# A change to a kernel

A Trainium2 kernel in raw Bass. Each change is traced through the code before it is run; then its result is given, and at the end why.

## The inputs

From the reference program:

~~~python
D_MODEL = 1024
BATCH = 1
SEQ = 256
DEPTH = 1
MIX_WIDTH = D_MODEL
ATT_HEADS = 8
ATT_HEAD_DIM = 64
ATT_W = ATT_HEADS * ATT_HEAD_DIM
ROPE_DIM = ATT_HEAD_DIM // 4
ROPE_THETA = 500000.0
MOBA_BLOCK = 256
MOBA_TOPK = 3
Q_BLOCK = 64
MLSTM_HEADS = 4
MLSTM_QK_DIM = 64
MLSTM_V_DIM = 128
ML_QK_W = MLSTM_HEADS * MLSTM_QK_DIM
ML_V_W = MLSTM_HEADS * MLSTM_V_DIM
MLSTM_CHUNK = 64
D_FF = 4 * D_MODEL
EPS = 1e-6
IN_SPLITS = (ATT_W, ATT_W, ATT_W, ML_QK_W, ML_QK_W, ML_V_W, ML_V_W, MLSTM_HEADS, MLSTM_HEADS)
IN_WIDTH = 3 * ATT_W + 2 * ML_QK_W + 2 * ML_V_W + 2 * MLSTM_HEADS
DEPTH_2 = 2
ATTN_HEADS = 4
HEAD_DIM = 64
ATTN_W = ATTN_HEADS * 2 * HEAD_DIM
ROT_DIM = HEAD_DIM // 4
Q_BLOCK_2 = 128
CONV_W = 512
CONV_K = 31
D_FF_2 = ((int(math.ceil(8 * D_MODEL / 3)) + 255) // 256) * 256
N_BRANCH = 2
Q_OFF = 0
K_OFF = Q_OFF + ATTN_W
V_OFF = K_OFF + ATTN_W
C_OFF = V_OFF + ATTN_W
G_OFF = C_OFF + 2 * CONV_W
N_IN = G_OFF + N_BRANCH * D_MODEL
N_MOD = 6
def setup_inputs(seed=0):
    out = dict(first_inputs(seed))
    for name, value in second_inputs(seed + 1).items():
        if name != "x":
            out[name + "_2"] = value
    return out
def setup_inputs(seed=0):
    import zlib
    import numpy as np
    out = dict(_drawn_inputs(seed))
    spreads = {}
    factors = {'b_igate': 28.357,
     'g_mlstm_out': 3.505,
     'g_mix_post': 3.405,
     'g_mlp_pre': 4.018,
     'g_mlp_post': 4.231,
     'ada_b_2': 3.423,
     'norm1_g_2': 8.0,
     'lambda_q1_2': 6.925,
     'lambda_k1_2': 5.012,
     'subln_g_2': 38.71,
     'dw_conv_b_2': 25.402,
     'conv_ln_g_2': 45.947,
     'conv_ln_b_2': 43.769,
     'norm2_g_2': 8.0,
     'final_g_2': 32.152,
     'lambda_q2_2': 2.698}
    for name, (base, spread) in spreads.items():
        noise = np.random.default_rng([zlib.crc32(name.encode()), seed]).standard_normal(out[name].shape)
        drawn = base * np.exp(spread * noise) if base else spread * noise
        out[name] = __import__('jax').numpy.asarray(drawn.astype(out[name].dtype))
    for name, factor in factors.items():
        out[name] = (out[name] * factor).astype(out[name].dtype)
    return out
~~~

## The kernel

This version passes the check below. Parts that the changes do not touch are left out, as marked.

~~~python
from contextlib import ExitStack
import numpy as np
import concourse.bass as bass
from concourse import mybir
F32 = mybir.dt.float32
F32R = mybir.dt.float32r
I32 = mybir.dt.int32
ALU = mybir.AluOpType
ACT = mybir.ActivationFunctionType
AX = mybir.AxisListType
P = 128
S = 256
TT = S // P
D = 1024
KD = D // P
GF = 512
GT = GF // P
CK = 4
RING = 3
LEAD = 2
EPS = 1e-6
EPS_SUB = 1e-5
QK = 64
# ... lines 24 to 29 stand in the diff
TAPS = 31
WARM = 4
MH = 4
F0 = 32
LAYERS = 2
MODS = 48
ADA_W = D
ADA_T = ADA_W // P
ADA_GROUPS = MODS // ADA_T
ADA_RING = 3
ADA_P = KD
LAMBDA_INIT = [0.8 - 0.6 * float(np.exp(-0.3 * l)) for l in range(LAYERS)]
MAGIC = 1.5 * 2.0 ** 23
TWO_PI = (6.28125, 0.0019350051879882812, 3.0199157663446332e-07)
# ... lines 44 to 50 stand in the diff
    i = np.arange(P)
    c[:, C_ID:C_ID + P] = np.eye(P)
    half = QK // 8
    freq = 500000.0 ** (-np.arange(0, 2 * half, 2, dtype=np.float32) / np.float32(2 * half))
    for p in range(P):
        d = p % QK
        if d < half:
            c[p + half, C_ROT + p] = -1.0
        elif d < 2 * half:
            c[p - half, C_ROT + p] = 1.0
        if d < 2 * half:
            c[p, C_FREQ] = freq[d % half]
    c[:, C_ONE:C_ONE + P] = 1.0
# ... lines 64 to 73 stand in the diff
        self.n = {}
    def __call__(self, name, by=1):
        self.n[name] = self.n.get(name, 0) + by
        return self.n[name]
    def seen(self, name):
        return self.n.get(name, 0)
class Own:
    def __init__(self, eng, sem, steps):
        self.eng, self.sem, self.steps, self.n, self.last = eng, sem, steps, Tally(), None
    def __call__(self, ins, name=None, value=None):
# ... lines 84 to 87 left out
    def settle(self):
        self.eng.wait_ge(self.sem(self.last[0]), self.last[1])
def plan(t):
    chunks, groups = [], {}
    def group(name, w, cols, tiles, start=0):
        _, ids = groups.setdefault(name, (len(groups), []))
        for k in range(start, tiles, CK):
            nk = min(CK, tiles - k)
# ... lines 96 to 127 left out
def two_blocks(nc, t, consts, out):
    chunks, groups = plan(t)
# ... lines 130 to 147 left out
    for l in range(LAYERS):
        srcs += [(("norm1", l), t["norm1_g_2"][l], KD), (("norm2", l), t["norm2_g_2"][l], KD), (("subln", l), t["subln_g_2"][l], 1),
                 (("convb", l), t["dw_conv_b_2"][l], GT), (("lng", l), t["conv_ln_g_2"][l], GT), (("lnb", l), t["conv_ln_b_2"][l], GT)]
# ... lines 151 to 154 left out
    NMOD = LAYERS * MODS
    landed, count = [], [0] * RING
    for c, (nk, parts) in enumerate(chunks):
        count[c % RING] += 16 * len(parts)
        landed.append(count[c % RING])
    whole = [False] * NCH
    for name, (_, ids) in groups.items():
        for c in ids:
            whole[c] = len(name) == 3 and name[1] in ("attn", "conv")
    splits = list(np.cumsum([not w for w in whole]))
    with ExitStack() as ctx:
        def sb(name, shape, dt=F32, on=ctx):
            return on.enter_context(nc.sbuf_tensor(name, shape, dt))
        def ps(name, shape):
            return ctx.enter_context(nc.psum_tensor(name, shape, F32))
        sems = {}
        def sem(name):
# ... lines 172 to 177 stand in the diff
        raw = sb("raw", [P, RING, CK, GF])
        hi = sb("hi", [P, RING, CK, GF], F32R)
        lo = sb("lo", [P, RING, CK, GF], F32R)
        ada_raw = sb("ada_raw", [P, ADA_RING, ADA_W])
        ada_acc = sb("ada_acc", [P, 2, ADA_W])
        cst = sb("cst", [P, C_ALL])
        x = sb("x", [P, KD, S])
        act_hi = sb("act_hi", [P, KD, S], F32R)
        act_lo = sb("act_lo", [P, KD, S], F32R)
        hf = sb("hf", [P, 4, S])
        sq = sb("sq", [P, KD, S])
        rstd = sb("rstd", [P, 2, S])
# ... lines 190 to 193 left out
        convw = sb("convw", [P, LAYERS * GT, TAPS])
        ca = sb("ca", [P, 2, KD])
        cols = sb("cols", [P, 40])
        small = sb("small", [P, 24])
        nlam = sb("nlam", [P, LAYERS])
        mixA = ExitStack()
        qk1 = sb("qk1", [P, KD, S], on=mixA)
        v1 = sb("v1", [P, TT, GF], on=mixA)
        early = ExitStack()
        xin = sb("xin", [P, TT, D], on=early)
        early.close()
        mqk = sb("mqk", [P, 4, S], on=mixA)
        mv = sb("mv", [P, TT, GF], on=mixA)
        mo = sb("mo", [P, 4, S], on=mixA)
        wg = sb("wg", [P, KD, F0 + MH], on=mixA)
        att = ExitStack()
        att_hi = sb("att_hi", [P, 4, S], F32R, on=att)
        att_lo = sb("att_lo", [P, 4, S], F32R, on=att)
        att.close()
        hng = sb("hng", [P, KD, S], on=mixA)
        gbias = sb("gbias", [F0 + MH, 1], on=mixA)
        gate = sb("gate", [4, 8, S], on=mixA)
        acol = sb("acol", [P, TT, 4], on=mixA)
        start = ExitStack()
        rows = sb("rows", [P, P], on=start)
        adab = sb("adab", [P, P], on=start)
# ... lines 220 to 235 stand in the diff
        v2 = sb("v2", [P, TT, GF], on=mixB)
        gates = sb("gates", [P, 16, S], on=mixB)
        cu = sb("cu", [P, GT, S + TAPS - 1], on=mixB)
        cacc = sb("cacc", [P, GT, S], on=mixB)
        csq = sb("csq", [P, GT, S], on=mixB)
        on = sb("on", [P, GT, S], on=mixB)
# ... lines 242 to 247 left out
        outt = sb("outt", [P, TT, D], on=last)
# ... lines 249 to 252 left out
        ident = cst[:, C_ID:C_ID + P]
        rot = cst[:, C_ROT:C_ROT + P]
        ones = cst[:, C_ONE:C_ONE + P]
# ... lines 256 to 258 left out
        def banks(name):
            g = groups[name][0]
            return mm[:, 2 * (g % 2):2 * (g % 2) + 2, :]
        def tile_of(src, f):
            return src[:, f // 2, (f % 2) * S:(f % 2) * S + S]
# ... lines 264 to 277 stand in the diff
            sp.dma_start(cst[:, 0:C_ADD], consts[:, 0:C_ADD]).then_inc(sem("squares_loaded"), 16)
            for half in range(2):
                f = slice(half * D // 2, (half + 1) * D // 2)
                for tt in range(TT):
                    sp.dma_start(xin[:, tt, f], t["x"][0, tt * P:tt * P + P, f]).then_inc(sem(f"x_loaded{half}"), 16)
# ... lines 283 to 285 left out
            for c, (nk, parts) in enumerate(chunks):
# ... lines 287 to 293 left out
                if c >= RING:
                    if whole[c - RING]:
                        sp.wait_ge(sem("mm_done"), c - RING + 1)
                    else:
                        sp.wait_ge(sem("lo_done"), int(splits[c - RING]))
                if c == 2:
                    sp.dma_start(cst[:, C_ADD:], consts[:, C_ADD:]).then_inc(sem("const_loaded"), 16)
                for at, w, src in parts:
                    sp.dma_start(raw[:, c % RING, 0:nk, at:at + w], src).then_inc(sem(f"raw_loaded{c % RING}"), 16)
            for i in range(4):
                kh, tt = i // TT, i % TT
                sp.wait_ge(sem(f"out_ready{kh}"), tt + 1)
                f = slice(kh * GF, kh * GF + GF)
                sp.dma_start(out[0, tt * P:tt * P + P, f], outt[:, tt, f]).then_inc(sem("stored"), 16)
            sp.wait_ge(sem("stored"), 64)
        @block.tensor
        def _(pe):
            n = Tally()
            def bank(i):
                used = n.seen(f"bank{i}")
                n(f"bank{i}")
                if used:
                    pe.wait_ge(sem(f"bank{i}_free"), used)
                return pa if i == "a" else pv[i]
            def full(ins, i):
                ins.then_inc(sem(f"bank{i}_full"), 1)
                filled(i)
            def wait(name, by=1):
                pe.wait_ge(sem(name), n(name, by))
# ... lines 323 to 327 left out
            def tile_products(b0, slot, kk, k, tiles, acts, ends, which=range(3)):
                pairs = products(slot, acts)
                for f in tiles:
                    o = mm[:, b0 + f // 2, (f % 2) * S:(f % 2) * S + S]
                    fs = slice(f * P, f * P + P)
                    for i, (w, a) in enumerate(pairs):
                        if i in which:
                            ins = pe.matmul(o, w[:, kk, fs], a[:, k, :], start=(k == 0 and i == 0 and f % 2 == 0),
                                            stop=(ends and i == len(pairs) - 1), skip_group_check=True)
                return ins
            def begin(name, j):
                g, ids = groups[name]
                c = ids[j]
                if j == 0 and g >= 2:
                    pe.wait_ge(sem(f"group_free{g % 2}"), g // 2)
                if whole[c]:
                    pe.wait_ge(sem(f"raw_loaded{c % RING}"), landed[c])
                else:
                    pe.wait_ge(sem("lo_done"), int(splits[c]))
            def chunk(name, j, *acts, token_major=False, ready=None, per=1):
                g, ids = groups[name]
# ... lines 349 to 352 left out
                for kk in range(nk):
# ... lines 354 to 360 left out
                    if ready and k % per == 0:
                        wait(ready)
# ... lines 363 to 377 left out
                ins.then_inc(sem("mm_done"), 1)
# ... lines 379 to 408 left out
            def keep_warm():
                if n.seen("bank1"):
                    pe.wait_ge(sem("bank1_free"), n.seen("bank1"))
# ... lines 412 to 419 left out
            def scores(qk, u):
                b = bank(0)
                r = slice(QK * (u % 2), QK * (u % 2) + QK)
                q, k = qk[r, u // 2, :], qk[r, 4 + u // 2, :]
                pe.matmul(b[:, 0:P], q[:, 0:P], k[:, 0:P], start=True, stop=True)
                full(pe.matmul(b[:, P:3 * P], q[:, P:S], k, start=True, stop=True), 0)
            turned = []
            def turn(p):
                wait("probs_ready")
                b = bank(1)
                turned.append(n.seen("bank1"))
                for i in range(3):
                    ins = pe.transpose(b[:, i * P:(i + 1) * P], p[:, i * P:(i + 1) * P], ident)
                full(ins, 1)
            def apply_v(pt, v, f0, width, r0, last):
                pe.wait_ge(sem("bank1_free"), turned.pop(0))
                b = bank(2) if r0 == 0 else pv[2]
                o = b[r0:r0 + width, :]
                pe.matmul(o[:, 0:S], v[:, 0, f0:f0 + width], pt[:, 0:S], start=True, stop=False, skip_group_check=True)
                ins = pe.matmul(o[:, P:S], v[:, 1, f0:f0 + width], pt[:, S:3 * P], start=False, stop=True, skip_group_check=True)
                if last:
                    full(ins, 2)
            def head_squares():
                wait("hsq_ready")
                full(pe.matmul(bank("a")[:, 0:S], ones, sq[:, 0, :], start=True, stop=True), "a")
            pe.wait_ge(sem("squares_loaded"), 16)
            for j in range(4):
                if j % 2 == 0:
                    pe.wait_ge(sem(f"x_loaded{j // 2}"), 16 * TT)
# ... lines 449 to 461 left out
            full(pe.matmul(bank(0)[:], ones[0:1, :], posf[0:1, :], start=True, stop=True), 0)
            keep_warm()
            product(("in", 0), act_hi, act_lo, ready="norm_ready")
            pe.wait_ge(sem("conv_weights_loaded"), 32)
            b = bank(2)
            for i in range(LAYERS * GT):
                ins = pe.transpose(b[:, 32 * i:32 * i + TAPS], cwr[0:TAPS, i // GT, (i % GT) * P:(i % GT + 1) * P], ident[0:TAPS, 0:TAPS])
            full(ins, 2)
            chunk(("in", 1), 0, act_hi, act_lo)
            pe.wait_ge(sem(freed(("in", 0))[0]), freed(("in", 0))[1])
            rope(qk1, "q")
            chunk(("in", 1), 1, act_hi, act_lo)
            pe.wait_ge(sem(freed(("in", 1))[0]), freed(("in", 1))[1])
            rope(qk1, "k")
            chunk(("in", 2), 0, act_hi, act_lo, token_major=True)
            wait("lam_ready")
            full(pe.matmul(bank(2)[:, 0:LAYERS], ones[0:1, :], lams[0:1, 8:8 + LAYERS], start=True, stop=True), 2)
            wait("rope_done", 4)
            scores(qk1, 0)
            pe.wait_ge(sem("gate_weights_loaded"), 64)
            b = bank(2)
# ... lines 483 to 510 stand in the diff
                pe.matmul(b[:, 0:S], k[:, 0:P], q, start=True, stop=True)
                full(pe.matmul(b[:, S:3 * P], k[:, P:S], q[:, P:S], start=True, stop=True), 0)
# ... lines 513 to 536 stand in the diff
                else:
                    sum_squares()
                keep_warm()
            for g in range(8):
                product(("up", g), act_hi, act_lo, ready="norm_ready" if g == 0 else None)
            product(("down", 0), u_hi, u_lo, ready="u_ready", per=4)
# ... lines 543 to 549 left out
            for l in range(LAYERS):
                product((l, "in", 3), act_hi, act_lo, ready="norm_ready")
                for g in (4, 0):
                    product((l, "in", g), act_hi, act_lo)
                chunk((l, "in", 1), 0, act_hi, act_lo)
                pe.wait_ge(sem(freed((l, "in", 0))[0]), freed((l, "in", 0))[1])
                rope(qk2, "q")
                chunk((l, "in", 1), 1, act_hi, act_lo)
                chunk((l, "in", 2), 0, act_hi, act_lo, token_major=True)
                pe.wait_ge(sem(freed((l, "in", 1))[0]), freed((l, "in", 1))[1])
# ... lines 560 to 563 left out
                def heads_out(half, ks):
                    name = (l, "attn", half)
                    g, ids = groups[name]
# ... lines 567 to 572 left out
                    if GT - 1 in ks:
                        ins.then_inc(sem("mm_done"), 1)
# ... lines 575 to 579 left out
                for i in range(UNITS):
# ... lines 581 to 583 left out
                    if i % 2 == 0 and i >= 2:
                        if i == 2:
                            pe.wait_ge(sem(freed((l, "in", 2))[0]), freed((l, "in", 2))[1])
# ... lines 587 to 595 left out
                wait("conv_done", GT)
# ... lines 597 to 619 left out
            def turn_output(kh, to):
                wait("outf_ready", GT)
# ... lines 622 to 644 left out
        def _(act):
            a = Own(act, sem, "act_step")
            n = Tally()
            def wait(name, by=1):
                act.wait_ge(sem(name), n(name, by))
            def full(i):
                wait(f"bank{i}_full")
                return pa if i == "a" else pv[i]
            def split(c):
                if c >= NCH or whole[c]:
                    return
                act.wait_ge(sem(f"raw_loaded{c % RING}"), landed[c])
                if c >= RING:
                    act.wait_ge(sem("mm_done"), c - RING + 1)
                nk = chunks[c][0]
                a(act.activation(hi[:, c % RING, 0:nk, :], raw[:, c % RING, 0:nk, :], ACT.Copy), "hi_done")
# ... lines 661 to 663 left out
            def complete(name):
                act.wait_ge(sem("mm_done"), groups[name][1][-1] + 1)
                return banks(name)
            def evacuate(name, dst, func=ACT.Copy, scale=1.0):
                a(act.activation(dst, complete(name), func, scale=scale), *freed(name))
            loaded = [None]
            def log_tables():
                if loaded[0] != "log":
                    act.preload_act_table_set("natural_log_exp_and_others")
                loaded[0] = "log"
            def exp_tables():
                if loaded[0] != "exp":
                    act.preload_act_table_set("exp_and_others")
                loaded[0] = "exp"
            def other(func):
                loaded[0] = None
                return func
            def rstd_from(width, eps, slot, n=S, i="a"):
                log_tables()
                b = full(i)
                a(act.activation(rstd[:, slot, 0:n], b[:, 0:n], ACT.Ln, scale=1.0 / width, bias=small[:, eps:eps + 1]), f"bank{i}_free")
                a.settle()
                a(act.activation(rstd[:, slot, 0:n], rstd[:, slot, 0:n], ACT.Exp, scale=-0.5), "rstd_ready")
            def squares_of_x(ready="x_ready"):
                log_tables()
                for pair in range(KD // 2):
                    wait(ready)
                    k = slice(2 * pair, 2 * pair + 2)
                    a(act.activation(sq[:, k, :], x[:, k, :], ACT.Square), "sq_ready")
            def squares_late(name):
                log_tables()
                for k in (slice(0, 2), slice(2, 4), slice(4, 6), slice(6, 7), slice(7, 8)):
                    if k.stop < KD:
                        wait("x_ready")
                    else:
                        act.wait_ge(sem(freed(name)[0]), freed(name)[1])
# ... lines 700 to 705 left out
            def high(src, dst, ready, done, scale=1.0):
                wait(ready)
                a(act.activation(dst, src, ACT.Copy, scale=scale), done)
# ... lines 709 to 714 left out
            def take_turned(pt):
                a(act.activation(pt, full(1)[:, 0:3 * P], ACT.Copy), "bank1_free")
# ... lines 717 to 724 left out
            rstd_from(D, 0, 0)
            split(1)
            high_of_norm(lambda k: hng[:, k, :])
            wait("c_loaded")
            a(act.activation(ca[:, 0, :], pcols("c"), ACT.Exp, scale=-1.0), "c_exp_ready")
            wait("lam_dots_ready")
            a(act.activation(lams[0:1, 4:8], lams[0:1, 0:4], ACT.Exp), "lam_exps_ready")
            steps(("in", 0))
            evacuate(("in", 0), qk1[:, 0:4, :])
            split(groups[("in", 1)][1][0] + LEAD)
            wait("angles_ready")
            a(act.activation(tabs[:, :, :], tabs[:, :, :], other(ACT.Sin)), "tables_ready")
            split(groups[("in", 1)][1][1] + LEAD)
            evacuate(("in", 1), qk1[:, 4:8, :])
            log_tables()
            split(groups[("in", 2)][1][0] + LEAD)
            exps(0, sA, pA)
            wait("gates_biased")
            a(act.activation(gate[:, 2, :], gate[:, 1, :], ACT.Abs))
            a.settle()
# ... lines 745 to 758 stand in the diff
                    elif name[1] == 3:
                        evacuate(name, mqk[:, :, :])
                    elif name[1] == 4:
                        evacuate(name, mv[:, :, :])
# ... lines 763 to 789 stand in the diff
                for b in range(2):
                    a(act.activation(sq[:, 2 * b:2 * b + 2, :], src[:, b, :].rearrange("p (a s) -> p a s", a=2), ACT.Square), "sq_ready")
                wait("half_done")
                src = banks((stage, 1))
                for b in range(2):
                    if b:
                        complete((stage, 1))
                    a(act.activation(sq[:, 4 + 2 * b:6 + 2 * b, :], src[:, b, :].rearrange("p (a s) -> p a s", a=2), ACT.Square), "sq_ready")
                rstd_from(D, 0, 0)
            for c in groups[("out", 0)][1][1:] + groups[("out", 1)][1][1:]:
                split(c + LEAD)
            post_norm("out")
            squares_of_x()
            rstd_from(D, 0, 1)
            high_of_norm(lambda k: hf[:, k % 4, :])
            for g in range(8):
                steps(("up", g))
                if g:
                    act.wait_ge(sem("u_ready"), g)
                a(act.activation(sq[:, 0:4, :], complete(("up", g)), ACT.Relu), *freed(("up", g)))
                a.settle()
# ... lines 811 to 816 left out
            for l in range(LAYERS):
# ... lines 818 to 833 left out
                def head_of(h):
                    b = pv[2]
                    act.wait_ge(sem("bank2_full"), heads_at[l * ATTN_HEADS + h])
# ... lines 837 to 898 left out
        def _(pool):
# ... lines 900 to 908 left out
            for r, col, bias in ((0, 3072, "b_igate"), (F0, 3072 + MH, "b_fgate")):
                pool.dma_start(wg[:, :, r:r + MH], t["w_in"][0, :, col:col + MH].rearrange("(k p) f -> p k f", p=P)).then_inc(sem("gate_weights_loaded"), 16)
                pool.dma_start(gbias[r:r + MH, :], t[bias].rearrange("o h -> h o")).then_inc(sem("gate_weights_loaded"), 16)
        @block.vector
        def _(dve):
            v = Own(dve, sem, "dve_step")
            n = Tally()
            def wait(name, by=1):
                dve.wait_ge(sem(name), n(name, by))
            def full(i):
                wait(f"bank{i}_full")
                return pv[i]
            def link(ins, name=None, value=None):
                v(ins, name, value)
                v.settle()
            def split(c):
                if c >= NCH or whole[c]:
                    return
                dve.wait_ge(sem("hi_done"), int(splits[c]))
                nk = chunks[c][0]
                v(dve.tensor_tensor(lo[:, c % RING, 0:nk, :], raw[:, c % RING, 0:nk, :], hi[:, c % RING, 0:nk, :].bitcast(F32),
                                    ALU.subtract), "lo_done")
# ... lines 931 to 935 left out
                link(dve.tensor_tensor(modT[:, mc], full(2)[:, 0:ADA_T], adabT[:, mc], ALU.add), "bank2_free")
# ... lines 937 to 955 left out
            def complete(name):
                dve.wait_ge(sem("mm_done"), groups[name][1][-1] + 1)
                return banks(name)
            def low(src, d_hi, d_lo, hi_done, done, scale=None, shift=None):
                wait(hi_done)
                h = d_hi.bitcast(F32)
                if scale is not None:
                    ins = dve.scalar_tensor_tensor(out=d_lo, in0=src, scalar=scale, in1=h, op0=ALU.mult, op1=ALU.subtract)
                elif shift is not None:
                    ins = dve.scalar_tensor_tensor(out=d_lo, in0=src, scalar=shift, in1=h, op0=ALU.add, op1=ALU.subtract)
                else:
                    ins = dve.tensor_tensor(d_lo, src, h, ALU.subtract)
                v(ins, done)
            def normalise(gain, slot, dst, shift=None):
                wait("rstd_ready")
# ... lines 971 to 983 left out
            def conv_work(l):
                for j, k in [(j, 2 * part + a) for part in range(2) for j in range(TAPS) for a in range(2)]:
# ... lines 986 to 990 left out
                    else:
                        dve.wait_ge(sem(f"conv_step{k}"), v.n.seen(f"conv_step{k}"))
                        v(dve.scalar_tensor_tensor(out=cacc[:, k, :], in0=src, scalar=w, in1=cacc[:, k, :], op0=ALU.mult, op1=ALU.add), name)
                    yield
            def softmax_max(u, s):
# ... lines 996 to 1002 left out
                dve.sem_inc(sem("max_ready"), 1)
# ... lines 1004 to 1026 left out
            for j in range(4):
# ... lines 1028 to 1031 left out
                dve.sem_inc(sem("x_tiles_ready"), 1)
# ... lines 1033 to 1039 left out
            link(dve.tensor_copy(adabT[:], b[:, P:P + NMOD]), "bank0_free")
            dve.sem_inc(sem("c_loaded"), 1)
# ... lines 1042 to 1048 left out
            wait("lam_loaded", 16 * 4 * LAYERS)
# ... lines 1050 to 1055 left out
            v(dve.tensor_scalar(convw[:], full(2)[:, 0:32 * LAYERS * GT].rearrange("p (i j) -> p i j", j=32)[:, :, 0:TAPS], 0.5, None, ALU.mult), "bank2_free")
            wait("lam_exps_ready")
            e = lams[0:1, 4:8].rearrange("o (l c) -> o l c", c=2)
            link(dve.tensor_tensor(lams[0:1, 8:10], e[:, :, 1], e[:, :, 0], ALU.subtract))
            link(dve.tensor_scalar(lams[0:1, 8:9], lams[0:1, 8:9], -LAMBDA_INIT[0], None, ALU.add))
            v(dve.tensor_scalar(lams[0:1, 9:10], lams[0:1, 9:10], -LAMBDA_INIT[1], None, ALU.add), "lam_ready")
            b = full(0)
            dve.wait_ge(sem("const_loaded"), 16)
            link(dve.tensor_scalar(hf[:, 2:4, :], b[:].rearrange("p (a s) -> p a s", a=2), cst[:, C_FREQ:C_FREQ + 1], None, ALU.mult), "bank0_free")
            reduce_angles(0, hf[:, 2, :])
            reduce_angles(1, hf[:, 3, :])
            advance(groups[("in", 1)][1][0])
            wait("tables_ready")
            rope(qk1, 0, "q")
            advance(groups[("in", 1)][1][1])
            rope(qk1, 0, "k")
            advance(groups[("in", 2)][1][0])
            link(dve.tensor_copy(nlam[:], full(2)[:, 0:LAYERS]), "bank2_free")
            def gate_rows():
                wait("softplus_ready")
                link(dve.scalar_tensor_tensor(out=gate[:, 3, :], in0=gate[:, 1, :], scalar=0.0, in1=gate[:, 2, :], op0=ALU.min, op1=ALU.subtract))
                link(dve.tensor_tensor_scan(gate[:, 4, :], gate[:, 3, :], gate[:, 7, :], 0.0, ALU.add, ALU.add))
# ... lines 1078 to 1084 stand in the diff
                r = small[:, 14 + 2 * i:16 + 2 * i]
                link(dve.reciprocal(r, small[:, 6 + 2 * i:8 + 2 * i]))
                v(dve.tensor_scalar(p[:, i, 0:P], p[:, i, 0:P], r[:, 0:1], None, ALU.mult))
                v(dve.tensor_scalar(p[:, i, P:3 * P], p[:, i, P:3 * P], r[:, 1:2], None, ALU.mult), "probs_ready")
            def low_of_heads(h):
                low(hf[:, h % 2, :], att_hi[:, h, :], att_lo[:, h, :], "act_hi_ready", "act_ready")
                v.settle()
            softmax_max(0, sA)
            b = full(2)
            wait("gate_weights_loaded", 64)
            v(dve.tensor_scalar(gate[:, 0, :], b[0:MH, 0:S], gbias[0:MH, :], None, ALU.add))
            v(dve.tensor_scalar(gate[:, 1, :], b[F0:F0 + MH, 0:S], gbias[F0:F0 + MH, :], None, ALU.add), "bank2_free")
# ... lines 1097 to 1105 stand in the diff
                    name, j = todoA[i]
# ... lines 1107 to 1163 stand in the diff
                n("sq_ready", rest)
            def post_norm(stage, gain):
                add_squares(2)
                wait("rstd_ready")
                n("half_done")
                n("sq_ready", 4)
                for pair in range(KD // 2):
                    name = (stage, pair // 2)
                    src = complete(name)
                    for a in range(2):
                        k = 2 * pair + a
                        f = k % GT
                        ins = dve.scalar_tensor_tensor(out=hf[:, f, :], in0=tile_of(src, f), scalar=gain[:, k:k + 1], in1=rstd[:, 0, :],
                                                       op0=ALU.mult, op1=ALU.mult)
                        v(ins, *(freed(name) if f == GT - 1 else ()))
                    v.settle()
                    k, f = slice(2 * pair, 2 * pair + 2), slice(2 * (pair % 2), 2 * (pair % 2) + 2)
                    link(dve.tensor_tensor(x[:, k, :], x[:, k, :], hf[:, f, :], ALU.add), "x_ready")
            for c in groups[("out", 0)][1][1:] + groups[("out", 1)][1][1:]:
# ... lines 1183 to 1186 left out
                steps(("up", g))
# ... lines 1188 to 1193 left out
            def update(name, half, gain):
                src = banks(name)
                for f in range(GT):
# ... lines 1197 to 1207 left out
                    if f % 2 and not (half and f == 3):
                        v.settle()
                        dve.sem_inc(sem("x_ready"), 1)
            for l in range(LAYERS):
# ... lines 1212 to 1274 left out
                link(dve.tensor_scalar(hf[:, 2, :], full(0)[:, 0:S], 1.0 / GF, None, ALU.mult), "bank0_free")
                link(dve.tensor_tensor(cacc[:], cacc[:], hf[:, 2:3, :].to_broadcast([P, GT, S]), ALU.subtract), "centred")
                heads_normed(3)
                wait("rstd_ready")
# ... lines 1279 to 1299 left out
                for g in range(11):
# ... lines 1301 to 1304 left out
                    dve.sem_inc(sem("u_f32_ready"), 1)
# ... lines 1306 to 1309 left out
                for half in range(2):
                    ids = groups[(l, "down", half)][1]
# ... lines 1312 to 1320 left out
            wait("rstd_ready")
# ... lines 1322 to 1346 left out
~~~

## The check

Each version is built for the chip and then run in the instruction-level simulator with its race detector on. The run must end, and the outputs must be finite and agree with the reference within bounds. A version can fail by a data race, a semaphore race, a deadlock, NaN or inf, wrong values, a read of memory that it has not written, or a refusal by the build. The simulator fills memory that was never written with NaN and refuses most reads of bytes that still belong to an earlier tile.

## Change 1, to the kernel above

~~~diff
--- before.py
+++ after.py
@@ -24,6 +24,7 @@
 SCALE = QK ** -0.5
 ATTN_HEADS = 4
 FAR = 3e38
+FAR_EXP = 41.0
 TAPS_AT_IN = (5, 8, 8, 8, 8, 0, 8, 0)
 TAPS_IN_UNIT = (8, 8, 8, 8, 8, 8, 14, 14)
 UNITS = 8
@@ -44,7 +45,7 @@
 PI = float(np.float32(np.pi))
 BEFORE_PI = 3.1415925
 C_ID, C_ROT, C_ONE = 0, P, 2 * P
-C_ADD, C_MUL, C_FREQ = 3 * P, 6 * P, 9 * P
+C_ADD, C_UP, C_FREQ = 3 * P, 6 * P, 9 * P
 C_ALL = 9 * P + 1
 def constants():
     c = np.zeros((P, C_ALL), np.float32)
@@ -64,10 +65,9 @@
     tri = np.where(i[None, :] <= i[:, None], 0.0, -1e30)
     c[:, C_ADD:C_ADD + P] = tri
     c[:, C_ADD + 2 * P:C_ADD + 3 * P] = tri
-    up = (i[:, None] <= i[None, :]).astype(np.float32)
-    c[:, C_MUL:C_MUL + P] = up
-    c[:, C_MUL + P:C_MUL + 2 * P] = 1.0
-    c[:, C_MUL + 2 * P:C_MUL + 3 * P] = up
+    up = np.where(i[:, None] <= i[None, :], 0.0, -1e30)
+    c[:, C_UP:C_UP + P] = up
+    c[:, C_UP + 2 * P:C_UP + 3 * P] = up
     return c
 class Tally:
     def __init__(self):
@@ -172,6 +172,7 @@
             if name not in sems:
                 sems[name] = nc.alloc_semaphore(name)
             return sems[name]
+        gate_rows_dram = nc.dram_tensor("gate_rows_dram", [MH, 2 * S], F32).ap()
         mm = ps("mm", [P, 4, GF])
         pa = ps("pa", [P, GF])
         pv = [ps(f"pv{i}", [P, GF]) for i in range(3)]
@@ -220,16 +221,18 @@
         cwr = sb("cwr", [P, LAYERS, GF], on=start)
         posi = sb("posi", [1, 2 * S], I32, on=start)
         posf = sb("posf", [1, 2 * S], on=start)
+        lamr = sb("lamr", [1, LAYERS * 2, 2, QK], on=start)
+        lamp = sb("lamp", [1, LAYERS * 2, QK], on=start)
         start.close()
         sA = sb("sA", [P, 2, 3 * P], on=mixA)
         pA = sb("pA", [P, 2, 3 * P], on=mixA)
         ptA = sb("ptA", [P, 2, 3 * P], on=mixA)
-        bcA = sb("bcA", [P, 2, 2 * S], on=mixA)
+        bcA = sb("bcA", [P, MH, 2 * S], on=mixA)
+        sM = sb("sM", [P, 2, 3 * P], on=mixA)
+        pM = sb("pM", [P, 2, 3 * P], on=mixA)
         emA = sb("emA", [P, 2, S], on=mixA)
-        hmA = sb("hmA", [P, 2, S], on=mixA)
-        lamr = sb("lamr", [1, LAYERS * 2, 2, QK], on=mixA)
-        lamp = sb("lamp", [1, LAYERS * 2, QK], on=mixA)
         lams = sb("lams", [1, 16], on=mixA)
+        hmA = qk1[:, 0:2, :]
         mixA.close()
         mixB = ExitStack()
         qk2 = sb("qk2", [P, KD, S], on=mixB)
@@ -264,14 +267,13 @@
         def freed(name):
             g = groups[name][0]
             return f"group_free{g % 2}", g // 2 + 1
-        fill_at = {0: 0, MH: 1}
         ahead_of_norm = [("out", 1), ("down", 1)] + [(l, stage, 1) for l in range(LAYERS) for stage in ("out", "down")]
         todoA = [(("in", 2), 1)] + [(("in", g), j) for g in (3, 4, 5) for j in range(2)]
         def todoB(l):
             return [((l, "in", g), j) for g in (5, 6, 7, 8) for j in range(2)]
         def out_chunks(l):
             return sorted(groups[(l, "out", 0)][1] + groups[(l, "out", 1)][1])
-        filled, heads_at = Tally(), []
+        filled, heads_at, sums_at, squares_at = Tally(), [], [], []
         block = ctx.enter_context(nc.Block())
         @block.sync
         def _(sp):
@@ -483,28 +485,7 @@
             for k in range(KD):
                 ins = pe.matmul(b[0:F0 + MH, 0:S], wg[:, k, :], hng[:, k, :], start=(k == 0), stop=(k == KD - 1))
             full(ins, 2)
-            for i in range(UNITS + 1):
-                if i < len(todoA):
-                    name, j = todoA[i]
-                    chunk(name, j, act_hi, act_lo, token_major=name in (("in", 2), ("in", 4)))
-                if i + 1 < UNITS:
-                    scores(qk1, i + 1)
-                if i < UNITS:
-                    turn(pA[:, i % 2, :])
-                u = i - 1
-                if u == 0:
-                    pe.wait_ge(sem(freed(("in", 2))[0]), freed(("in", 2))[1])
-                if u >= 0:
-                    apply_v(ptA[:, u % 2, :], v1, u * QK, QK, QK * (u % 2), u % 2 == 1)
-            wait("gate_rows_ready")
-            b = bank(0)
-            for tt in range(TT):
-                ins = pe.transpose(b[:, 4 * tt:4 * tt + 4], gate[:, 5, tt * P:tt * P + P], ident[0:4, 0:4])
-            full(ins, 0)
-            for g in (3, 4):
-                pe.wait_ge(sem(freed(("in", g))[0]), freed(("in", g))[1])
             def m_scores(h):
-                full(pe.matmul(bank(1)[:], ident[0:4, h:h + 1].to_broadcast([4, P]), gate[:, 2:4, :], start=True, stop=True), 1)
                 b = bank(0)
                 r = slice(QK * (h % 2), QK * (h % 2) + QK)
                 q, k = mqk[r, h // 2, :], mqk[r, 2 + h // 2, :]
@@ -513,24 +494,61 @@
             def m_sums(h):
                 wait("mweights_ready")
                 b = bank(2)
-                w = pA[:, h % 2, :]
+                w = pM[:, h % 2, :]
                 f = slice(h * P, (h + 1) * P)
                 pe.matmul(b[:, 0:S], mv[:, 0, f], w[:, 0:S], start=True, stop=False, skip_group_check=True)
                 pe.matmul(b[:, P:S], mv[:, 1, f], w[:, S:3 * P], start=False, stop=True, skip_group_check=True)
                 pe.matmul(b[:, S:2 * S], ones, w[:, 0:S], start=False, stop=False, skip_group_check=True)
                 full(pe.matmul(b[:, S + P:2 * S], ones, w[:, S:3 * P], start=False, stop=True, skip_group_check=True), 2)
-            m_scores(0)
-            for h in range(MH + 1):
+                sums_at.append(filled.seen(2))
+            def out_pieces(half, ks):
+                name = ("out", half)
+                g, ids = groups[name]
+                for k in ks:
+                    j, kk = divmod(k, CK)
+                    if kk == 0:
+                        begin(name, j)
+                    if half == 0:
+                        wait("act_ready")
+                    ins = tile_products(2 * (g % 2), ids[j] % RING, kk, k, range(GT), ((att_hi, att_lo), (act_hi, act_lo))[j], k == KD - 1)
+                    if kk == CK - 1:
+                        ins.then_inc(sem("mm_done"), 1)
+            for i in range(UNITS):
+                if i < len(todoA):
+                    name, j = todoA[i]
+                    chunk(name, j, act_hi, act_lo, token_major=name in (("in", 2), ("in", 4)))
+                if i + 1 < UNITS:
+                    scores(qk1, i + 1)
+                else:
+                    out_pieces(0, (0, 1))
+                    for g in (3, 4):
+                        pe.wait_ge(sem(freed(("in", g))[0]), freed(("in", g))[1])
+                    m_scores(0)
+                turn(pA[:, i % 2, :])
+                u = i - 1
+                if u == 0:
+                    pe.wait_ge(sem(freed(("in", 2))[0]), freed(("in", 2))[1])
+                if u >= 0:
+                    apply_v(ptA[:, u % 2, :], v1, u * QK, QK, QK * (u % 2), u % 2 == 1)
+                if i == 3:
+                    wait("gate_rows_ready")
+                    b = bank(0)
+                    for tt in range(TT):
+                        ins = pe.transpose(b[:, 4 * tt:4 * tt + 4], gate[:, 5, tt * P:tt * P + P], ident[0:4, 0:4])
+                    full(ins, 0)
+            out_pieces(1, (0,))
+            u = UNITS - 1
+            apply_v(ptA[:, u % 2, :], v1, u * QK, QK, QK * (u % 2), True)
+            out_pieces(0, (2,))
+            for h, (half, ks) in enumerate(((1, (1,)), (0, (3,)), (1, (2,)), (1, (3,)))):
+                m_sums(h)
                 if h + 1 < MH:
                     m_scores(h + 1)
-                if h < MH:
-                    m_sums(h)
-                if h in fill_at:
-                    chunk(("out", fill_at[h]), 0, att_hi, att_lo, ready=None if fill_at[h] else "act_ready")
-                if h:
-                    head_squares()
-            for half in range(2):
-                chunk(("out", half), 1, act_hi, act_lo, ready=None if half else "act_ready")
+                out_pieces(half, ks)
+                head_squares()
+                squares_at.append(filled.seen("a"))
+            out_pieces(0, (4, 5, 6, 7))
+            chunk(("out", 1), 1, act_hi, act_lo)
             for late in (True, False):
                 if late:
                     sum_squares_late(((6, 7),))
@@ -745,14 +763,46 @@
             a(act.activation(gate[:, 2, :], gate[:, 2, :], ACT.Exp, scale=-1.0))
             a.settle()
             a(act.activation(gate[:, 2, :], gate[:, 2, :], ACT.Ln, bias=1.0), "softplus_ready")
-            for i in range(UNITS + 1):
+            exp_tables()
+            def m_exps(h):
+                wait("mexp_arg_ready")
+                a(act.activation(sM[:, h % 2, :], sM[:, h % 2, :], ACT.Exp))
+                a(act.activation(emA[:, h % 2, :], bcA[:, h, S:2 * S], ACT.Exp, scale=2.0), "mexp_done")
+            def m_sums_out(h):
+                b = pv[2]
+                act.wait_ge(sem("bank2_full"), sums_at[h])
+                a(act.activation(sq[:, 0, :], b[:, 0:S], ACT.Square), "hsq_ready")
+                a(act.activation(bcA[:, h, 0:S], b[:, S:2 * S], ACT.Square), "den_ready")
+                if h >= 2:
+                    act.wait_ge(sem("of_ready"), MH + h - 1)
+                a(act.activation(hmA[:, h % 2, :], b[:, 0:S], ACT.Copy), "bank2_free", sums_at[h])
+            def m_root(h):
+                log_tables()
+                wait("head_sum_ready")
+                i = h % 2
+                a(act.activation(rstd[:, i, :], emA[:, i, :], ACT.Ln, scale=1.0 / P))
+                a.settle()
+                a(act.activation(rstd[:, i, :], rstd[:, i, :], ACT.Exp, scale=-0.5), "rstd_ready")
+            def m_high(h):
+                high(hf[:, h % 2, :], act_hi[:, 4 + h, :], "of_ready", "act_hi_ready")
+            for i in range(UNITS):
                 if i < len(todoA):
                     name, j = todoA[i]
                     split(groups[name][1][j] + LEAD)
+                else:
+                    m_exps(0)
+                    m_exps(1)
+                    evacuate(("in", 5), mo[:, :, :], ACT.Tanh, 0.5)
                 if i + 1 < UNITS:
                     exps(i + 1, sA, pA)
-                if i < UNITS:
-                    take_turned(ptA[:, i % 2, :])
+                take_turned(ptA[:, i % 2, :])
+                if i == 1:
+                    wait("gate_rows_ready")
+                    act.dma_start(gate_rows_dram[:, :], gate[:, 2:4, :].rearrange("h r s -> h (r s)")).then_inc(sem("gates_out"), 16)
+                if i == 2:
+                    act.wait_ge(sem("gates_out"), 16)
+                    for h in range(MH):
+                        act.dma_start(bcA[:, h, :], gate_rows_dram[h].partition_broadcast(P)).then_inc(sem("gates_spread"), 16)
                 if i < len(todoA) and j == 1:
                     if name[1] == 2:
                         evacuate(name, v1[:, :, :])
@@ -763,27 +813,20 @@
                 if i >= 2 and i % 2 == 0:
                     h = i // 2 - 1
                     high(hf[:, h % 2, :], att_hi[:, h, :], "of_ready", "act_hi_ready")
-            def m_exps(h):
-                a(act.activation(bcA[:, h % 2, :], full(1)[:], ACT.Copy), "bank1_free")
-                wait("mexp_arg_ready")
-                a(act.activation(sA[:, h % 2, :], sA[:, h % 2, :], ACT.Exp), "mexp_done")
-                if h >= 2:
-                    act.wait_ge(sem("hm_ready"), h - 1)
-                a(act.activation(emA[:, h % 2, :], bcA[:, h % 2, S:2 * S], ACT.Exp), "mexp_done")
-            def m_norm(h):
-                wait("hm_ready")
-                a(act.activation(sq[:, 0, :], hmA[:, h % 2, :], ACT.Square), "hsq_ready")
-                rstd_from(P, 0, h % 2)
-                high(hf[:, h % 2, :], act_hi[:, 4 + h, :], "of_ready", "act_hi_ready")
-            m_exps(0)
-            evacuate(("in", 5), mo[:, :, :], other(ACT.Tanh), 0.5)
-            for h in range(MH + 1):
-                if h in fill_at:
-                    split(groups[("out", fill_at[h])][1][0] + LEAD)
-                if h + 1 < MH:
-                    m_exps(h + 1)
+            split(groups[("out", 0)][1][0] + LEAD)
+            high(hf[:, 1, :], att_hi[:, MH - 1, :], "of_ready", "act_hi_ready")
+            for h in range(MH):
+                m_sums_out(h)
                 if h:
-                    m_norm(h - 1)
+                    m_high(h - 1)
+                m_root(h)
+                if h + 2 < MH:
+                    m_exps(h + 2)
+                if h == 2:
+                    split(groups[("out", 1)][1][0] + LEAD)
+            m_high(MH - 1)
+            a.n("banka_free", MH)
+            n("banka_full", MH)
             def post_norm(stage):
                 log_tables()
                 src = complete((stage, 0))
@@ -1078,7 +1121,8 @@
                 link(dve.tensor_tensor(gate[:, 5, :], gate[:, 0, :], gate[:, 4, :], ALU.subtract))
                 link(dve.tensor_tensor_scan(gate[:, 6, :], gate[:, 5, :], gate[:, 5, :], 0.0, ALU.max, ALU.max))
                 link(dve.tensor_scalar(gate[:, 2, :], gate[:, 6, :], -1.0, None, ALU.mult))
-                link(dve.tensor_tensor(gate[:, 3, :], gate[:, 2, :], gate[:, 4, :], ALU.subtract), "gate_rows_ready")
+                link(dve.tensor_tensor(gate[:, 3, :], gate[:, 2, :], gate[:, 4, :], ALU.subtract))
+                link(dve.tensor_scalar(gate[:, 3, :], gate[:, 3, :], FAR_EXP, None, ALU.min), "gate_rows_ready")
             def probs(u, p):
                 i = u % 2
                 wait("exp_done", 2)
@@ -1097,9 +1141,46 @@
             v.settle()
             dve.sem_inc(sem("gates_biased"), 1)
             link(dve.memset(gate[:, 7, :], 0.0))
-            for i in range(UNITS + 1):
-                if i < UNITS:
-                    probs(i, pA)
+            def m_args(h):
+                i = h % 2
+                b = bcA[:, h, :]
+                dve.wait_ge(sem("gates_spread"), 16 * MH)
+                v(dve.scalar_tensor_tensor(out=sM[:, i, 0:S], in0=b[:, 0:S], scalar=acol[:, 0, h:h + 1], in1=cst[:, C_UP:C_UP + S],
+                                           op0=ALU.add, op1=ALU.add))
+                v(dve.scalar_tensor_tensor(out=sM[:, i, S:3 * P], in0=b[:, P:S], scalar=acol[:, 1, h:h + 1], in1=cst[:, C_UP + S:C_UP + 3 * P],
+                                           op0=ALU.add, op1=ALU.add), "mexp_arg_ready")
+            def m_weights(h):
+                i = h % 2
+                wait("mexp_done")
+                link(dve.scalar_tensor_tensor(out=pM[:, i, :], in0=full(0)[:, 0:3 * P], scalar=SCALE, in1=sM[:, i, :],
+                                              op0=ALU.mult, op1=ALU.mult), "bank0_free")
+                dve.sem_inc(sem("mweights_ready"), 1)
+            def m_larger(h):
+                i = h % 2
+                wait("den_ready")
+                link(dve.tensor_tensor(emA[:, i, :], emA[:, i, :], bcA[:, h, 0:S], ALU.max))
+            def m_total(h):
+                i = h % 2
+                dve.wait_ge(sem("banka_full"), squares_at[h])
+                link(dve.scalar_tensor_tensor(out=emA[:, i, :], in0=emA[:, i, :], scalar=EPS * P, in1=pa[:, 0:S], op0=ALU.mult, op1=ALU.add), "banka_free", squares_at[h])
+                dve.sem_inc(sem("head_sum_ready"), 1)
+            def m_final(h):
+                i = h % 2
+                wait("rstd_ready")
+                link(dve.scalar_tensor_tensor(out=hf[:, 2 + i, :], in0=hmA[:, i, :], scalar=cols[:, 32 + h:33 + h], in1=rstd[:, i, :],
+                                              op0=ALU.mult, op1=ALU.mult))
+                if h == 0:
+                    dve.wait_ge(sem(freed(("in", 5))[0]), freed(("in", 5))[1])
+                v(dve.scalar_tensor_tensor(out=hf[:, i, :], in0=mo[:, h, :], scalar=1.0, in1=hf[:, 2 + i, :], op0=ALU.add, op1=ALU.mult), "of_ready", MH + h + 1)
+            def m_low(h):
+                low(hf[:, h % 2, :], act_hi[:, 4 + h, :], act_lo[:, 4 + h, :], "act_hi_ready", "act_ready")
+                v.settle()
+            def take_heads(h):
+                v(dve.tensor_copy(hf[:, h % 2, :], full(2)[:, 0:S]), "bank2_free")
+                v.settle()
+                dve.sem_inc(sem("of_ready"), 1)
+            for i in range(UNITS):
+                probs(i, pA)
                 if i == 0:
                     gate_rows()
                 if i < len(todoA):
@@ -1107,57 +1188,36 @@
                     advance(groups[name][1][j])
                 if i + 1 < UNITS:
                     softmax_max(i + 1, sA)
+                if i == 3:
+                    link(dve.tensor_copy(acol[:].rearrange("p t h -> p (t h)"), full(0)[:, 0:8]), "bank0_free")
                 if i % 2 == 1 and i >= 3:
                     low_of_heads(i // 2 - 1)
+                if i == 5:
+                    m_args(0)
+                if i == 6:
+                    m_args(1)
                 if i >= 2 and i % 2 == 0:
-                    h = i // 2 - 1
-                    v(dve.tensor_copy(hf[:, h % 2, :], full(2)[:, 0:S]), "bank2_free")
-                    v.settle()
-                    dve.sem_inc(sem("of_ready"), 1)
-            low_of_heads(UNITS // 2 - 1)
-            link(dve.tensor_copy(acol[:].rearrange("p t h -> p (t h)"), full(0)[:, 0:8]), "bank0_free")
-            def m_args(h):
-                dve.wait_ge(sem("bank1_free"), UNITS + h + 1)
-                i = h % 2
-                v(dve.tensor_scalar(sA[:, i, 0:S], bcA[:, i, 0:S], acol[:, 0, h:h + 1], 0.0, ALU.add, ALU.min))
-                v(dve.tensor_scalar(sA[:, i, S:3 * P], bcA[:, i, P:S], acol[:, 1, h:h + 1], 0.0, ALU.add, ALU.min), "mexp_arg_ready")
-            def m_weights(h):
-                i = h % 2
-                wait("mexp_done", 2)
-                link(dve.tensor_tensor(sA[:, i, :], sA[:, i, :], cst[:, C_MUL:C_MUL + 3 * P], ALU.mult))
-                link(dve.scalar_tensor_tensor(out=pA[:, i, :], in0=full(0)[:, 0:3 * P], scalar=SCALE, in1=sA[:, i, :],
-                                              op0=ALU.mult, op1=ALU.mult), "bank0_free")
-                dve.sem_inc(sem("mweights_ready"), 1)
-            def m_out(h):
-                i = h % 2
-                b = full(2)
-                d = hf[:, 2 + i, :]
-                link(dve.tensor_tensor(d, b[:, S:2 * S], emA[:, i, :], ALU.max))
-                link(dve.scalar_tensor_tensor(out=d, in0=b[:, S:2 * S], scalar=-1.0, in1=d, op0=ALU.mult, op1=ALU.max))
-                link(dve.reciprocal(d, d))
-                link(dve.tensor_tensor(hmA[:, i, :], b[:, 0:S], d, ALU.mult), "bank2_free")
-                dve.sem_inc(sem("hm_ready"), 1)
-            def m_final(h):
-                i = h % 2
-                wait("rstd_ready")
-                link(dve.scalar_tensor_tensor(out=hf[:, 2 + i, :], in0=hmA[:, i, :], scalar=cols[:, 32 + h:33 + h], in1=rstd[:, i, :],
-                                              op0=ALU.mult, op1=ALU.mult))
-                dve.wait_ge(sem(freed(("in", 5))[0]), freed(("in", 5))[1])
-                v(dve.scalar_tensor_tensor(out=hf[:, i, :], in0=mo[:, h, :], scalar=1.0, in1=hf[:, 2 + i, :], op0=ALU.add, op1=ALU.mult), "of_ready", MH + h + 1)
-                low(hf[:, i, :], act_hi[:, 4 + h, :], act_lo[:, 4 + h, :], "act_hi_ready", "act_ready")
-                v.settle()
-            m_args(0)
+                    take_heads(i // 2 - 1)
             m_weights(0)
-            for h in range(MH + 1):
-                if h in fill_at:
-                    split(groups[("out", fill_at[h])][1][0] + LEAD)
+            take_heads(MH - 1)
+            split(groups[("out", 0)][1][0] + LEAD)
+            low_of_heads(MH - 1)
+            for h in range(MH):
+                m_larger(h)
                 if h + 1 < MH:
-                    m_args(h + 1)
                     m_weights(h + 1)
-                if h < MH:
-                    m_out(h)
                 if h:
                     m_final(h - 1)
+                m_total(h)
+                if h:
+                    m_low(h - 1)
+                if h + 2 < MH:
+                    m_args(h + 2)
+            m_final(MH - 1)
+            m_low(MH - 1)
+            split(groups[("out", 1)][1][0] + LEAD)
+            n("bank2_full", MH)
+            v.n("bank2_free", MH)
             def add_squares(rest):
                 wait("sq_ready", 2)
                 v(dve.tensor_tensor(sq[:, 0:2, :], sq[:, 0:2, :], sq[:, 2:4, :], ALU.add), "sq_added")
~~~

### Trace

1. Hunks, in order.
- `FAR_EXP`. `C_MUL` becomes `C_UP`, an additive mask.
- New DRAM tensor `gate_rows_dram`.
- `lamr` and `lamp` move to `start`. `bcA` grows to 4 heads. `sM` and `pM` are new. `hmA` aliases `qk1[:, 0:2]`.
- `fill_at` goes. `sums_at` and `squares_at` come.
- PE: the gate transpose moves to i=3. The bank1 row broadcast goes. `out_pieces` interleaves chunks of out0 and out1.
- ACT: DRAM round trip of gate rows, new `m_exps`, `m_sums_out`, `m_root`, `m_high`, and tally bumps.
- DVE: row 3 gets a min with 41. `m_args`, `m_larger`, `m_total`, `m_final`, `m_low` replace the old chain.

2. Does SBUF overlap hurt? Inside `start`: rows 512, adab 512, cwr 4096, posi 2048 and posf 2048 end at 9216. `lamr` takes 9216..11264 and `lamp` ends at 12288. sA, pA and ptA take 3072 each, so `bcA` starts at 9216 and covers both. `bcA` is written by ACT's DMA at i=2, after `wait("lam_dots_ready")` and after `wait("gate_rows_ready")`, an increment DVE issues behind its lambda work. `lams` stays in `mixA`. No live reader remains.

3. Space: mixA grows by 4096+6144-2048-3072 = 5120 bytes. Printed tensors before mixA sum to 139052, the mixA part before `start` is 42148, and the tail is 25664: 206864 of about 212992. Lines 190-193 are left out, so the total cannot be formed. They hold `tabs` and small tables at least. This stays a residual risk.

4. Gate rows. DVE settles row 2, row 3 and then the min, which carries `gate_rows_ready`. ACT waits for it at i=1, writes DRAM with +16, and waits `gates_out` 16 at i=2 before four reads. DVE waits `16 * MH` = 64, all four complete. The Trainium skill's DMA page says only the completion semaphore orders such DMAs; both waits use the full count.

5. Bank0 at i=3: PE issues scores(4), turn(3), apply_v(2), then the transpose. DVE does probs(3), softmax_max(4), then the `acol` copy with `full(0)`. Apply_v(2) needs take_heads(0), done at DVE i=2. Turn(3) needs probs(3), earlier in the same DVE trip. The internals of softmax_max are left out, but its call order matches the fills. No cycle appears.

6. Trip i=7. PE `out_pieces(0, (0, 1))` needs act_ready 1 and 2, from DVE i=3 and i=5. It needs group_free0 ≥ 3, from ACT evacuating in4 at i=4, and the lo of its first chunk, split at i=5. ACT first does `m_exps(0)` and `m_exps(1)`, whose args DVE gives at i=5 and i=6, then evacuates in5, whose products finished at PE i=6. Turn(7) follows and ACT can take it. Then `out_pieces(1, (0,))` needs group_free1 ≥ 3, given by that in5 evacuation. All advance.

7. Does chunk interleaving break mm_done? Calling out0's first chunk 12 and out1's 13, as the old issue order implies: out0 k=3 is issued at h=1 and increments to 13. Out1 k=3 at h=3 increments to 14. ACT splits 15 at h=2 and needs mm_done ≥ 13, met by PE h=1. Act_ready 4 for that piece comes from DVE `low_of_heads(3)`, before its m loop. The groups use mm banks 0-1 and 2-3, so their start flags clear different banks.

8. Head loop, h=0. DVE m_weights(0), take_heads(3). PE m_sums(0) fills bank2. ACT waits `sums_at[0]`, writes sq, den into `bcA[:, 0, 0:S]`, and hmA, then frees bank2. DVE m_larger(0), then m_weights(1) against PE m_scores(1), whose bank0 m_weights(0) freed. PE head_squares(0) fills `pa`; m_total(0) reads it; ACT m_root(0) follows; DVE m_args(2) lets ACT m_exps(2) run. DVE h=1 asks mexp_done 3, which is this one. For h=3, m_sums_out waits of_ready 6, given by m_final(1) at DVE h=2. No ring of waits.

9. Reuse. `sM[i]` is rewritten by m_args(h+2) after the linked m_weights(h). `pM[i]` is rewritten by m_weights(h+2) after m_larger(h) saw den_ready, hence after PE finished m_sums(h). `emA[i]` is rewritten by m_exps(h+2) behind m_root(h) on the same FIFO queue. `hmA[0]` at h=2 waits of_ready ≥ 5, which is m_final(0). Its first write waits bank2_full of m_sums(0), later on PE than scores(7), and matmuls complete in program order. `hf[i]` is rewritten by m_final(h+2) after m_low(h). Act_hi 4..7 come after in5, closed by `freed(("in", 5))`.

10. Could shared semaphores race? bank2_free rises from DVE for heads and then from ACT; PE's `bank(2)` wait stands between. banka_free moves ACT to DVE to ACT, with PE between. Tallies: ACT adds MH to banka_free and banka_full, DVE adds MH to bank2_full and bank2_free. How `Own` treats a given value is left out (84-87); the printed bumps match a value that does not advance the tally, as in the old of_ready use. The lists are filled in the PE block, traced before ACT and DVE.

11. Is `mexp_done` on the second op enough for sM? The ScalarE queue is strict FIFO by the Trainium skill's PSUM page, and the two args ops form the same pattern. The page speaks of order, and VectorE's stale-read warning concerns a read with no semaphore; here a semaphore on the later instruction is waited for. `probs` already does this in the passing version.

12. Values. The new output is num / sqrt(sum(num²)/P + EPS·max(den², em²)), which is the old head normalised after division. `scale=2.0` squares em; 2·41=82 gives about 4e35, finite. Can Ln meet zero? If the running max is 0 and weights vanish, em ≥ 1. If it is positive, the newest maximum has weight 1 and num is nonzero. Masked args near -1e30 give exp 0; causal args are ≤ 0, so dropping the min is harmless. The middle block of C_UP stays 0 from `np.zeros`, and const_loaded was waited for.

13. Operands. m_total reads one PSUM input, m_weights one. The DMAs touch only SBUF and DRAM and do not cast. `hmA[:, h % 2, :]` slices an access pattern legally.

14. Weighing: no fault is found on the printed lines. The riskiest new access is the bcA spread over old lambda bytes and its read, closed by `dve.wait_ge(sem("gates_spread"), 16 * MH)` and ACT's gate_rows_ready wait. What remains is the unformed space total. The forecast is a pass.

Verdict before the run: it passes the check (chance of passing: 76 in 100).

### Result

The version passed the check. It also gave the right result on a Trainium2 chip.

## Why change 1 passed

A near version failed with a data race:

~~~text
RaceCondition: Single-core race (core 0)
READ(emA) without proper synchronization with prior op WRITE(emA) which is Activation instruction #96, but this READ is only synchronized with Activation instructions through #93.
Prior Instruction I-9429 : ACT Activation wait:S[head_sum_ready]>=1 out=[dt.float32@emA_set:[[512, 128], [1, 256]]] in=[dt.float32@bcA_set+1280:[[2048, 128], [1, 256]], 0, 2, 0] func=ActivationFunctionType.Exp  update:S[mexp_done]++1
Current Instruction I-9432 : ACT Activation wait:S[head_sum_ready]>=1 out=[dt.float32@rstd_set:[[512, 128], [1, 256]]] in=[dt.float32@emA_set:[[512, 128], [1, 256]], 0, 0.0078125, 0] func=ActivationFunctionType.Ln  update:S[act_step]++1
~~~

From that version to this one:

~~~diff
--- before.py
+++ after.py
@@ -768,6 +768,4 @@
                 wait("mexp_arg_ready")
                 a(act.activation(sM[:, h % 2, :], sM[:, h % 2, :], ACT.Exp))
-                if h >= 2:
-                    act.wait_ge(sem("head_sum_ready"), h - 1)
                 a(act.activation(emA[:, h % 2, :], bcA[:, h, S:2 * S], ACT.Exp, scale=2.0), "mexp_done")
             def m_sums_out(h):
@@ -820,9 +818,9 @@
             for h in range(MH):
                 m_sums_out(h)
-                if h + 2 < MH:
-                    m_exps(h + 2)
                 if h:
                     m_high(h - 1)
                 m_root(h)
+                if h + 2 < MH:
+                    m_exps(h + 2)
                 if h == 2:
                     split(groups[("out", 1)][1][0] + LEAD)
~~~

The place most easily broken is `emA[:, i, :]`. It first holds the exponential from `m_exps(h)`, then DVE's `m_larger(h)` and `m_total(h)` turn it into the head's sum. ACT's `m_root(h)` reads that sum, and `m_exps(h + 2)` reuses the slot.

Here `m_root(h)` waits for `head_sum_ready`, reads `emA` in the Ln and calls `a.settle()`. Only after that is `m_exps(h + 2)` issued, so the Ln has finished before its slot is rewritten.

The near version called `m_exps(h + 2)` before `m_root(h)`. Its extra wait, `head_sum_ready` at `h - 1`, is 1 for head 2. That put the Exp after `m_total(0)` had stored its sum, but before the Ln had read it.

The message names that pair. I-9429 is the Exp from `bcA_set+1280`, which is 2·512+256, head 2. I-9432 is head 0's Ln reading slot 0, ordered only through Activation #93 while the write is #96. By the code, the Ln would also have read head 2's exponential instead of head 0's sum; those values were not shown by a run.

The deciding rule comes from the message: a read after a write on ACT needs a wait, or an explicit drain, that covers the write's completion. The Trainium skill's VectorE page likewise says queue order does not make a same-engine read after write safe, and reports a stale ScalarE accumulator case.

The trace in hindsight. The forecast was right. Step 9 decided it: it placed the `emA` rewrite behind `m_root(h)`. It rested that on "the same FIFO queue" and did not name the `a.settle()` after the Ln, which is what makes the Ln complete first. Step 10 rested on the unprinted body of `Own`, step 5 on the inside of `softmax_max`, step 7 on an implied chunk numbering, and step 11 on `exps`, whose lines are left out. The pass settles the doubt of step 3: the build found space beyond the 206864 bytes counted. It also settles that the given-value tallies of step 10 raise no race in the simulator.

To carry over. When ACT work is reordered around a two-slot buffer that another engine updates in place, check that the last reader of a slot is issued and settled before the next head's writer. A wait for the other engine's update, put before that writer, does not protect a read of the slot that comes after the writer on ACT itself.
